# A change to a kernel

A Trainium2 kernel in Tile. Each change is traced through the code before it is run; then its result is given, and at the end why.

## The inputs

From the reference program:

~~~python
D_MODEL = 1024
BATCH = 1
SEQ = 512
DEPTH = 2
N_A_LAYERS = DEPTH // 2
N_B_LAYERS = DEPTH - N_A_LAYERS
SSM_GROUP = 16
SSM_GROUPS = D_MODEL // SSM_GROUP
SSM_STATE = 64
DT_MIN = 1e-3
DT_MAX = 1e-1
HEAD_DIM = 64
N_HEADS = D_MODEL // HEAD_DIM
DILATED_BRANCHES = ((128, 1), (512, 4), (2048, 16))
N_BRANCHES = len(DILATED_BRANCHES)
BRANCH_WIDTH = N_HEADS * HEAD_DIM
Q_WIDTH = N_BRANCHES * BRANCH_WIDTH
D_FF = 4 * D_MODEL
BLOCK = 128
EPS = 1e-6
NEG = -1e30
kernel_name = "yoco_s5_dilated_attn_hybrid"
_drawn_inputs = setup_inputs
def setup_inputs(seed: int = 0) -> dict:
    key = jax.random.key(seed)
    ks = jax.random.split(key, 24)
    f32 = jnp.float32
    def nrm(k, shape, std):
        return jax.random.normal(k, shape, f32) * std
    n_idx = jnp.arange(SSM_STATE, dtype=f32)
    gp = (N_A_LAYERS, SSM_GROUPS, SSM_STATE)
    return {
        "x": nrm(ks[0], (BATCH, SEQ, D_MODEL), 1.0),
        "c": nrm(ks[1], (BATCH, D_MODEL), 1.0),
        "ln_g": 1.0 + nrm(ks[2], (DEPTH, 2, D_MODEL), 0.02),
        "ada_w": nrm(ks[3], (DEPTH, 2, D_MODEL, 3 * D_MODEL), 0.5 * D_MODEL ** -0.5),
        "ada_b": nrm(ks[4], (DEPTH, 2, 3 * D_MODEL), 0.02),
        "ssm_lam_re": -0.5 + nrm(ks[5], gp, 0.01),
        "ssm_lam_im": math.pi * n_idx + nrm(ks[6], gp, 0.01),
        "ssm_log_dt": jax.random.uniform(ks[7], (N_A_LAYERS, SSM_GROUPS), f32, math.log(DT_MIN), math.log(DT_MAX)),
        "ssm_b_re": nrm(ks[8], gp + (SSM_GROUP,), (2 * SSM_GROUP) ** -0.5),
        "ssm_b_im": nrm(ks[9], gp + (SSM_GROUP,), (2 * SSM_GROUP) ** -0.5),
        "ssm_c_re": nrm(ks[10], (N_A_LAYERS, SSM_GROUPS, SSM_GROUP, SSM_STATE), 0.5),
        "ssm_c_im": nrm(ks[11], (N_A_LAYERS, SSM_GROUPS, SSM_GROUP, SSM_STATE), 0.5),
        "ssm_d": nrm(ks[12], (N_A_LAYERS, D_MODEL), 1.0),
        "ssm_w_glu": nrm(ks[13], (N_A_LAYERS, D_MODEL, 2 * D_MODEL), D_MODEL ** -0.5),
        "kv_g": 1.0 + nrm(ks[14], (D_MODEL,), 0.02),
        "kv_ada_w": nrm(ks[15], (D_MODEL, 2 * D_MODEL), 0.5 * D_MODEL ** -0.5),
        "kv_ada_b": nrm(ks[16], (2 * D_MODEL,), 0.02),
        "w_kv": nrm(ks[17], (D_MODEL, 2 * Q_WIDTH), D_MODEL ** -0.5),
        "attn_w_q": nrm(ks[18], (N_B_LAYERS, D_MODEL, Q_WIDTH), D_MODEL ** -0.5),
        "attn_w_o": nrm(ks[19], (N_B_LAYERS, BRANCH_WIDTH, D_MODEL), BRANCH_WIDTH ** -0.5),
        "mlp_w1": nrm(ks[20], (DEPTH, D_MODEL, D_FF), D_MODEL ** -0.5),
        "mlp_w2": nrm(ks[21], (DEPTH, D_FF, D_MODEL), D_FF ** -0.5),
        "final_g": 1.0 + nrm(ks[22], (D_MODEL,), 0.02),
    }
def setup_inputs(seed=0):
    import zlib
    import numpy as np
    out = dict(_drawn_inputs(seed))
    spreads = {}
    factors = {'ln_g': 4.254, 'ssm_lam_re': 8.0, 'kv_g': 8.0, 'kv_ada_b': 8.0, 'final_g': 2.835}
    for name, (base, spread) in spreads.items():
        noise = np.random.default_rng([zlib.crc32(name.encode()), seed]).standard_normal(out[name].shape)
        drawn = base * np.exp(spread * noise) if base else spread * noise
        out[name] = __import__('jax').numpy.asarray(drawn.astype(out[name].dtype))
    for name, factor in factors.items():
        out[name] = (out[name] * factor).astype(out[name].dtype)
    return out
~~~

## The kernel

This version passes the check below. Parts that the changes do not touch are left out, as marked.

~~~python
import math
from contextlib import ExitStack, contextmanager
import concourse.bass as bass
import concourse.tile as tile
from concourse import mybir
from concourse._compat import with_exitstack
F32 = mybir.dt.float32
F32R = mybir.dt.float32r
AF = mybir.ActivationFunctionType
ALU = mybir.AluOpType
P = 128
D = 1024
KT = D // P
T = 512
FF = 4 * D
L = 8
NC = T // L
GI = 32
EPS = 1e-6
MAGIC = 1.5 * 2.0 ** 23
TWO_PI_1 = 6.28125
TWO_PI_2 = 0.0019350051879882812
# ... lines 23 to 25 left out
TWO_PI = 6.283185
NEG = -1e30
C_ID = 0
C_ONE = 128
C_SWAP = 256
C_DK = 384
C_SG = 416
C_REP = 418
C_MSK = 546
C_BLK = 562
C_MOD = 566
C_IOTA = 598
C_N = 662
HALF = [slice(0, T // 2), slice(T // 2, T)]
M_W = [64 * (qb + 1) + (256 if qb else 128) for qb in range(4)]
def _constants():
# ... lines 42 to 64 left out
    for qb in range(4):
# ... lines 66 to 71 left out
        parts = [m2, m3, dist >= 0] + ([dist + P <= P] if qb else [])
        ms.append(np.where(np.concatenate(parts, 1), 0.0, NEG).astype(np.float32))
    return {"cst": c, "msk": np.concatenate(ms, 1)}
class Trunk:
    def __init__(self, ctx, tc, a, out):
        self.tc, self.nc, self.a, self.out = tc, tc.nc, a, out
        self.dbg = {}
        self.sb = ctx.enter_context(tc.tile_pool(name="sb", bufs=1))
        self.ps = ctx.enter_context(tc.tile_pool(name="ps", bufs=1, space=bass.MemoryType.PSUM))
        self.dram = ctx.enter_context(tc.tile_pool(name="dr", bufs=1, space=bass.MemoryType.DRAM))
        self.n = 0
    def t(self, shape, tag, bufs=1, dt=F32):
        self.n += 1
        return self.sb.tile(shape, dt, name=f"{tag}_{self.n}", tag=tag, bufs=bufs)
    def w(self, shape, dt=F32):
        return self.t(shape, "W", 13, dt)
    def hid(self, shape, dt=F32):
        return self.t(shape, "hid", 4, dt)
    def mm_ps(self):
        self.n += 1
        return self.ps.tile([P, 512], F32, name=f"mm{self.n}", tag="mm", bufs=4)
    def aux_ps(self):
        self.n += 1
        return self.ps.tile([P, 512], F32, name=f"aux{self.n}", tag="aux", bufs=4)
    def setup(self):
        nc, a = self.nc, self.a
        self.cst = self.t([P, C_N], "cst")
        nc.sync.dma_start(self.cst, a["cst"])
        self.ident = self.cst[:, C_ID:C_ID + P]
        self.ones = self.cst[:, C_ONE:C_ONE + P]
# ... lines 102 to 106 left out
        crow = self.t([KT, P], "vnat0")
        nc.sync.dma_start(crow, a["c"][0].rearrange("(k p) -> k p", p=P))
        pt = self.aux_ps()
        nc.tensor.transpose(pt[:, 0:KT], crow, self.ident[0:KT, 0:KT])
# ... lines 111 to 115 left out
        nc.vector.tensor_tensor(self.cs, pt[:, 0:KT], ex, ALU.mult)
        self.cb = self.t([P, KT, 32], "aacc")
        nc.gpsimd.tensor_copy(self.cb, self.cs.unsqueeze(2).broadcast_to([P, KT, 32]))
    def vectors_load(self):
        nc, a = self.nc, self.a
        rows = [("ln_g", a["ln_g"].rearrange("l n (k p) -> (l n k) p", p=P), 32),
                ("kv_g", a["kv_g"].rearrange("(k p) -> k p", p=P), 8),
                ("final_g", a["final_g"].rearrange("(k p) -> k p", p=P), 8),
                ("kv_b", a["kv_ada_b"].rearrange("(k p) -> k p", p=P), 16),
                ("ada_b", a["ada_b"].rearrange("l n (k p) -> (l n k) p", p=P), 96)]
        self.vec_rows = []
        for gi, grp in enumerate((rows[:4], rows[4:])):
            n = sum(r[2] for r in grp)
            nat = self.t([n, P], f"vnat{gi}")
            o = 0
            for _, ap, m in grp:
                nc.sync.dma_start(nat[o:o + m], ap)
                o += m
            self.vec_rows.append((grp, n, nat))
    def vectors(self):
        nc = self.nc
        self.vec = {}
        for gi, (grp, n, nat) in enumerate(self.vec_rows):
            pt = self.aux_ps()
            nc.tensor.transpose(pt[:, 0:n], nat, self.ident[0:n, 0:n])
            col = self.t([P, n], f"vcol{gi}")
            nc.scalar.copy(col, pt[:, 0:n])
            o = 0
            for name, _, m in grp:
                self.vec[name] = col[:, o:o + m]
                o += m
    def load_x(self):
        nc, a = self.nc, self.a
        xn = [self.hid([P, 4, 512]) for _ in range(2)]
        xv = a["x"][0].rearrange("(c i l) (s f) -> i s c l f", i=2, l=4, s=2)
        for i in range(2):
            for s in range(2):
                nc.sync.dma_start(xn[i][s * 64:(s + 1) * 64], xv[i, s])
        self.x_nat = xn
        self.h = [self.t([P, T], f"h{k}") for k in range(KT)]
    def norm_x(self):
        nc = self.nc
        xn = self.x_nat
        ss = self.t([P, L], "ss")
        junk = self.t([P, 512], "sqs")
        for l in range(L):
            nc.scalar.activation(junk, xn[l // 4][:, l % 4], AF.Square, accum_out=ss[:, l:l + 1])
        pt = self.aux_ps()
        nc.tensor.matmul(pt[:, 0:L], self.swap, ss, start=True, stop=True)
        self.rs = self.t([P, L], "rs")
        nc.scalar.activation(self.rs, pt[:, 0:L], AF.Sqrt, bias=self.eps, scale=1.0 / D)
        self.xg = [None] * 2
    def scale_x(self, hf):
        self.xg[hf] = self.w([P, 16, L, 16])
        for l in range(L):
            self.nc.scalar.activation(self.xg[hf][:, :, l], self.x_nat[l // 4][:, l % 4, hf * 256:(hf + 1) * 256]
                                      .rearrange("p (g c) -> p g c", c=16), AF.Identity, scale=self.rs[:, l:l + 1])
    def transpose_x(self, fts):
        nc = self.nc
        for ft in fts:
            for hb in range(2):
                pt = self.mm_ps().rearrange("p (r s c) -> p r s c", r=4, s=2)
                for r in range(4):
                    nc.tensor.transpose(pt[:, r], self.x_nat[hb][:, r, ft * P:(ft + 1) * P], self.ident)
                for s in range(2):
                    hv = self.h[ft + 4 * s].rearrange("p (c l) -> p l c", l=L)
                    nc.scalar.copy(hv[:, hb * 4:hb * 4 + 4], pt[:, :, s, :])
    def skip(self):
        nc = self.nc
        pt = self.aux_ps()
        nc.tensor.transpose(pt[0:32, 0:64], self.dn.rearrange("g e c -> g (e c)"), self.ident[0:64, 0:64])
        self.dT = self.t([32, 64], "dT")
        nc.scalar.copy(self.dT, pt[0:32, 0:64])
    def spread_vectors(self):
        nc = self.nc
        m = self.t([P, 3, KT], "ada0")
        nc.scalar.copy(m[:, 0:2].rearrange("p i k -> p (i k)"), self.vec["ada_b"][:, 0:16])
        nc.scalar.copy(m[:, 2], self.vec["ln_g"][:, 0:8])
        po = self.aux_ps()
        for j in range(8):
            nc.tensor.matmul(po[0:32, j * 24:(j + 1) * 24], self.cst[:, C_ID + j * 16:C_ID + (j + 2) * 16],
                             m.rearrange("p i k -> p (i k)"), start=True, stop=True)
        self.spread = self.t([32, 3, 4, 2, 8], "lam")
        for i in range(3):
            nc.scalar.copy(self.spread[:, i].rearrange("p f s j -> p j s f"),
                                  po[0:32, 0:192].rearrange("p (j i s f) -> p i j s f", i=3, j=8, s=2)[:, i])
    def ada_load(self, fts, tags):
        nc = self.nc
        w = self.a["ada_w"][0, 0].rearrange("(k p) (i s n) -> p k i s n", p=P, i=3, s=2)[:, :, 0:2, :,
                                                                                    fts[0] * P:(fts[-1] + 1) * P]
        n = len(fts) * P
        kk = 4 if n == P else 1
        tiles = []
        for j in range(KT // kk):
            if tags[j] is None:
                t = self.w([P, kk, 2, 2, n])
            else:
                t = self.t([P, kk, 2, 2, n], f"uz{tags[j]}")
            for k in range(kk):
                nc.sync.dma_start(t[:, k], w[:, j * kk + k])
                tiles.append(t[:, k])
        return tiles
    def ada_dot(self, pa, tiles, ks):
        nc = self.nc
        n = tiles[0].shape[-1]
        for k in ks:
            for j in range(4):
                nc.tensor.matmul(pa[j * 32:(j + 1) * 32, 0:n], self.cb[:, k], tiles[k][:, j // 2, j % 2],
                                 start=(k == 0), stop=(k == KT - 1), tile_position=(0, j * 32))
    def ada_first(self, fts, pa):
        nc = self.nc
        nf = len(fts)
        ng = nf * 8
        msk = self.cst[:, C_MSK:C_MSK + 16].unsqueeze(1).broadcast_to([P, ng, 16])
        sel = self.t([P, ng, 16], "vnat1" if nf == 1 else "sqs")
        nc.vector.tensor_tensor(sel, pa[:, 0:ng * 16].rearrange("p (g c) -> p g c", c=16), msk, ALU.mult)
        red = self.t([P, ng], f"red{nf}")
        nc.vector.tensor_reduce(red, sel, mybir.AxisListType.X, ALU.add)
        rep = self.cst[:, C_REP:C_REP + P]
        pm = self.aux_ps()
        sp = self.spread[:, :, fts[0]:fts[-1] + 1].rearrange("p i f s j -> p i (f s j)")
        for i in range(3):
            nc.tensor.matmul(pm[:, i * ng * 2:(i + 1) * ng * 2], rep[0:32], sp[:, i], start=(i == 0), stop=False)
        blk = self.cst[:, C_BLK:C_BLK + 4].rearrange("p (i s) -> p i s", i=2)
        rb = self.t([P, 2, nf, 2, 8], f"redb{nf}")
        for i in range(2):
            nc.vector.tensor_tensor(rb[:, i], red.rearrange("p (f g) -> p f g", f=nf).unsqueeze(2)
                                    .broadcast_to([P, nf, 2, 8]),
                                    blk[:, i].unsqueeze(1).unsqueeze(3).broadcast_to([P, nf, 2, 8]), ALU.mult)
        nc.tensor.matmul(pm[:, 0:ng * 4], rep, rb.rearrange("p i f s g -> p (i f s g)"), start=False, stop=True)
        m = self.t([P, 3, nf, 2, 8], f"mod{nf}")
        for i, ft in enumerate(fts):
            self.mod[ft] = m[:, :, i]
        def finish():
            nc.vector.tensor_copy(m.rearrange("p i f s g -> p (i f s g)"), pm[:, 0:ng * 6])
            nc.vector.scalar_tensor_tensor(m[:, 1], m[:, 1], 1.0, m[:, 2], ALU.add, ALU.mult)
        return finish
    def ssm_in_tr(self, ft):
        nc = self.nc
        self.unit[ft] = self.unit[ft] or {}
        self.unit[ft]["ups"] = []
        xg = self.xg[ft // 2]
        for hb in range(2):
            pt = self.mm_ps().rearrange("p (g x) -> p g x", g=4)
            for j in range(4):
                g = ft % 2 * 8 + hb * 4 + j
                nc.tensor.transpose(pt[:, j], xg[:, g].rearrange("p l c -> p (l c)"), self.ident)
            self.unit[ft]["ups"].append(pt)
    def ssm_in(self, ft, hbs):
        nc = self.nc
        u = self.unit[ft]
        ut = u["uu"][:, 0]
        for hb in hbs:
            pt = u["ups"][hb]
            if hb and ft > 1:
                for j in range(4):
                    for s in range(2):
                        sh, g = [self.mod[ft][:, i, s, 4 + j:5 + j] for i in range(2)]
                        cs = slice(s * NC, (s + 1) * NC)
                        nc.scalar.activation(ut[:, 4 + j, cs], pt[:, j, cs], AF.Identity, scale=g, bias=sh)
                continue
            sh, g = [self.mod[ft][:, i, :, hb * 4:hb * 4 + 4].rearrange("p s g -> p g s")
                     .unsqueeze(3).broadcast_to([P, 4, 2, NC]) for i in range(2)]
            uv = ut[:, hb * 4:hb * 4 + 4].rearrange("p g (s c) -> p g s c", s=2)
            nc.vector.tensor_tensor(uv, pt.rearrange("p g (s c) -> p g s c", s=2), g, ALU.mult)
            nc.vector.tensor_tensor(uv, uv, sh, ALU.add)
    def cmul(self, eng, outr, outi, ar, ai, br, bi, t1, t2):
        eng.tensor_tensor(outr, ar, br, ALU.mult)
        eng.tensor_tensor(t1, ai, bi, ALU.mult)
        eng.tensor_tensor(outi, ar, bi, ALU.mult)
        eng.tensor_tensor(t2, ai, br, ALU.mult)
        eng.tensor_tensor(outr, outr, t1, ALU.subtract)
        eng.tensor_tensor(outi, outi, t2, ALU.add)
    def pinned(self, *only):
        @contextmanager
        def cm():
            start = self.here()
            yield
            self.pin(start, *only)
        return cm()
    def here(self):
        return len(self.nc.cur_bb.bb.instructions)
    def pin(self, start, *only):
        nc = self.nc
        last = {}
        engines = [e.engine for e in only or (nc.tensor, nc.scalar, nc.vector, nc.gpsimd)]
        for i in nc.cur_bb.bb.instructions[start:]:
            if i.engine not in engines:
                continue
            if i.engine in last:
                self.after(i, last[i.engine])
            last[i.engine] = i
    def ssm_params(self):
        nc, a = self.nc, self.a
        v = nc.vector
        G = 64
        ld = self.t([G, 1], "ld")
        nc.sync.dma_start(ld, a["ssm_log_dt"][0].unsqueeze(1))
        lam = self.t([G, 2, G], "lam")
        nc.sync.dma_start(lam[:, 0], a["ssm_lam_re"][0])
        nc.sync.dma_start(lam[:, 1], a["ssm_lam_im"][0])
        lre, lim = lam[:, 0], lam[:, 1]
        bn = self.t([G, 2, 1024], "uz1")
        cn = self.t([G, 16, 2, G], "uz2")
        for i, nm in enumerate(("re", "im")):
            nc.sync.dma_start(bn[:, i], a["ssm_b_" + nm][0].rearrange("g n c -> g (n c)"))
        for i, nm in enumerate(("re", "im")):
            nc.sync.dma_start(cn[:, :, i], a["ssm_c_" + nm][0])
        dn = self.t([G, 2, 16], "dn")
        for e in range(2):
            nc.sync.dma_start(dn[:, e], a["ssm_d"][0].rearrange("(g c) -> g c", c=16))
        self.load_x()
        bz = self.t([P, 2, 528], "bz")
# ... lines 329 to 340 left out
        def two(y):
            return y.unsqueeze(1).broadcast_to([G, 2, G])
# ... lines 343 to 378 left out
        for vw, o, sgn in ((bn.rearrange("g i (n c) -> g c (i n)", c=16), bc[0], ((1, 1), (-1, 1))),
                           (cn.rearrange("g c i n -> g c (i n)"), bc[1], ((1, -1), (1, 1)))):
            for hb in range(2):
# ... lines 382 to 385 left out
                for j in range(2):
                    ov = o[:, j, :, hb * 8:hb * 8 + 8]
                    if j == 0 and sgn[j] == (1, 1):
                        nc.scalar.copy(ov, pv)
                        continue
                    for i in range(2):
                        od, pd = ov[i * 64:i * 64 + 64], pv[(i ^ j) * 64:(i ^ j) * 64 + 64]
# ... lines 393 to 398 left out
    def ssm_powers(self):
        nc = self.nc
        v = nc.vector
        pool = nc.gpsimd
        G = 64
        q, qx = self.q, self.qx
        pt = self.aux_ps().rearrange("p (i g) -> p i g", g=G)
        for i in range(6):
            nc.tensor.transpose(pt[:, i], q[:, i].rearrange("g s n -> g (s n)"), self.ident[0:G, 0:G])
        pw = self.w([P, 4, 8, G])
        pwr, pwi, pcr, pci = [pw[:, i] for i in range(4)]
        t1, t2, t3, t4 = [qx[:, 16 + 4 * i:20 + 4 * i] for i in range(4)]
        v.tensor_copy(pwr[:, 0], pt[:, 0])
        v.tensor_copy(pwi[:, 0], pt[:, 1])
        pc0 = pw[:, 0:2, 7]
        v.tensor_copy(pc0, pt[:, 4:6])
        rq = self.t([P, 2, GI], "rq")
        for s in range(2):
            rows = slice(s * 64, s * 64 + 64)
            v.tensor_copy(rq[rows], pt[rows, 2:4, s * GI:(s + 1) * GI])
        self.y8, self.r8 = rq[:, 0], rq[:, 1]
        self.cmul(v, pcr[:, 7], pci[:, 7], pc0[:, 0], pc0[:, 1], pwr[:, 0], pwi[:, 0], t3[:, 0], t4[:, 0])
        n = 1
        while n < 8:
            br = pwr[:, n - 1:n].broadcast_to([P, n, G])
            bi = pwi[:, n - 1:n].broadcast_to([P, n, G])
            lo, hi = slice(8 - 2 * n, 8 - n), slice(8 - n, 8)
            self.cmul(v, pcr[:, lo], pci[:, lo], pcr[:, hi], pci[:, hi], br, bi, t3[:, 0:n], t4[:, 0:n])
            m = min(n, 7 - n)
            self.cmul(pool, pwr[:, n:n + m], pwi[:, n:n + m], pwr[:, 0:m], pwi[:, 0:m], br[:, 0:m], bi[:, 0:m],
                      t1[:, 0:m], t2[:, 0:m])
            n *= 2
        self.pw = (pwr, pwi, pcr, pci, pc0[:, 0], pc0[:, 1])
    def ssm_turns(self):
        v = self.nc.vector
        er = self.hid([P, GI, NC])
        ei = self.hid([P, GI, NC])
        self.rot = (er, ei)
        c = self.cst[:, C_IOTA:C_IOTA + NC].unsqueeze(1).broadcast_to([P, GI, NC])
        v.tensor_tensor(er, c, self.y8.unsqueeze(2).broadcast_to([P, GI, NC]), ALU.mult)
        v.tensor_scalar(ei, er, MAGIC, None, ALU.add)
        v.scalar_tensor_tensor(er, ei, MAGIC, er, ALU.subtract, ALU.subtract)
    def ssm_rotation(self):
        act = self.nc.scalar.activation
        er, ei = self.rot
        act(ei, er, AF.Sin, scale=-TWO_PI)
        act(er, er, AF.Abs)
        act(er, er, AF.Sin, scale=-TWO_PI, bias=self.half_pi)
    def pw4(self, i, ft, s, n):
        g = s * GI + ft * 8
        return self.pw[i][:, 0:n, g:g + 8].rearrange("p l g -> p g l").unsqueeze(3).broadcast_to([P, 8, n, 16])
    def ch4(self, x, i, ft, s, n):
        g = s * GI + ft * 8
        return x[:, i, g:g + 8].unsqueeze(2).broadcast_to([P, 8, n, 16])
    def ssm_p_tiles(self, ft):
        u = self.unit[ft] = self.unit[ft] or {}
        u["pp"] = self.w([P, 16, 8, 16])
        u["zs"] = self.w([P, 4, 8, NC])
    def ssm_p(self, ft, s, eng, eng2=None):
        u = self.unit[ft]
        tz = u["zs"][:, 2 * s:2 * s + 2].rearrange("p i g c -> p (i g c)").rearrange("p (g l c) -> p g l c", g=8, c=16)
        for eng, g in ((eng, slice(0, 5)), (eng2, slice(5, 8))) if eng2 else ((eng, slice(0, 8)),):
            pp, tp = u["pp"][:, s * 8 + g.start:s * 8 + g.stop], tz[:, g]
            pr, pi, b1, b2 = [x[:, g] for x in (self.pw4(2, ft, s, 8), self.pw4(3, ft, s, 8),
                                               self.ch4(self.bT, 0, ft, s, 8), self.ch4(self.bT, 1, ft, s, 8))]
            eng.tensor_tensor(pp, pr, b1, ALU.mult)
            eng.tensor_tensor(tp, pi, b2, ALU.mult)
            eng.tensor_tensor(pp, pp, tp, ALU.add)
    def ssm_p_tr(self, ft, s):
        nc = self.nc
        u = self.unit[ft]
        if s == 0:
            u["pT"] = self.w([P, 16, P])
        for hb in (2 * s, 2 * s + 1):
            pt = self.aux_ps().rearrange("p (g x) -> p g x", g=4)
            for j in range(4):
                nc.tensor.transpose(pt[:, j], u["pp"][:, hb * 4 + j].rearrange("p l c -> p (l c)"), self.ident)
            nc.scalar.copy(u["pT"][:, hb * 4:hb * 4 + 4], pt)
    def ssm_q(self, ft, eng):
        nc = self.nc
        u = self.unit[ft] = self.unit[ft] or {}
        u["uu"] = (self.w if ft < 2 else self.hid)([P, 2, 8, P])
        q = u["q"] = self.t([P, 16, 8, 16], f"uz{(ft + 1) % 4}")
        fl = u["uu"][:, 1].rearrange("p g x -> p (g x)")
        for s in range(2):
            g = s * GI + ft * 8
            g8 = slice(s * 8, s * 8 + 8)
            nc.scalar.copy(q[:, g8, 0], self.cT[:, 0, g:g + 8])
            qs = q[:, g8, 1:8]
            tq = fl[:, 0:896].rearrange("p (g l c) -> p g l c", g=8, c=16)
            eng.tensor_tensor(qs, self.pw4(0, ft, s, 7), self.ch4(self.cT, 0, ft, s, 7), ALU.mult)
            eng.tensor_tensor(tq, self.pw4(1, ft, s, 7), self.ch4(self.cT, 1, ft, s, 7), ALU.mult)
            eng.tensor_tensor(qs, qs, tq, ALU.subtract)
        bz = u["bz"] = self.bz[ft % 2]
        for s in range(2):
            g = s * GI + ft * 8
            g8 = slice(s * 8, s * 8 + 8)
            b8 = bz[:, 0:512].rearrange("p (g x) -> p g x", x=32)[:, g8, 16:32]
            tb = fl[:, 896:1024].rearrange("p (g c) -> p g c", c=16)
            c0 = [self.pw[4 + i][:, g:g + 8].unsqueeze(2).broadcast_to([P, 8, 16]) for i in range(2)]
            eng.tensor_tensor(b8, c0[0], self.bT[:, 0, g:g + 8], ALU.mult)
            eng.tensor_tensor(tb, c0[1], self.bT[:, 1, g:g + 8], ALU.mult)
            eng.tensor_tensor(b8, b8, tb, ALU.add)
        dk = u["dk"] = self.t([32, 16, 32], "rstd", 2)
        for s in range(2):
            g = s * GI + ft * 8
            eng.tensor_tensor(dk[:, s * 8:s * 8 + 8], self.dT[:, g:g + 8].unsqueeze(2).broadcast_to([32, 8, 32]),
                              self.cst[0:32, C_DK:C_DK + 32].unsqueeze(1).broadcast_to([32, 8, 32]), ALU.mult)
    def ssm_k(self, ft):
        nc = self.nc
        u = self.unit[ft]
        bz, q, dk = u["bz"], u["q"], u["dk"]
        pk = self.aux_ps().rearrange("p (j x) -> p j x", j=4)
        for j in range(4):
            for i in range(3):
                for q_ in range(4):
                    g = j * 4 + q_
                    o = pk[q_ * 32:(q_ + 1) * 32, j]
                    if i == 0:
                        nc.tensor.matmul(o, bz[:, 32 * g + 16:32 * g + 48], q[:, g, 0:8].rearrange("p l c -> p (l c)"),
                                         start=True, stop=False)
                    elif i == 1:
                        nc.tensor.matmul(o[:, 16:], bz[:, 32 * g:32 * g + 32], q[:, g, 0:7].rearrange("p l c -> p (l c)"),
                                         start=False, stop=False)
                    else:
                        nc.tensor.matmul(o[:, 0:32], self.ident[0:32, 0:32], dk[:, g],
                                         start=False, stop=True, tile_position=(0, q_ * 32))
        u["pk"] = pk
    def ssm_k_copy(self, ft, rows=range(4)):
        nc = self.nc
        u = self.unit[ft]
        pk = u["pk"]
        mt = u["mt"] = self.mt[ft % 2]
        for a_ in rows:
            z0 = 2 * a_ * 16
            ar = slice(a_ * 32, (a_ + 1) * 32)
            for q_ in range(4):
                i = nc.scalar.copy(mt[ar, q_, :, z0:], pk[q_ * 32:(q_ + 1) * 32, :, 0:P - z0])
        self.act_mark = i.ins
    def ssm_rt(self, ft):
        nc = self.nc
        rt = self.unit[ft]["rt"] = self.t([P, 8, NC], "sqs")
        nc.scalar.copy(rt[:, :, 1:], self.r8[:, ft * 8:ft * 8 + 8].unsqueeze(2).broadcast_to([P, 8, NC - 1]))
        nc.gpsimd.memset(rt[:, :, 0], 0.0)
    def ssm_d(self, ft):
        nc = self.nc
        u = self.unit[ft]
        ut, pT = u["uu"][:, 0], u["pT"]
        pd = u["d"] = []
        for i in range(2):
            d = self.mm_ps().rearrange("p (g c) -> p g c", g=8)
            for gi in range(8):
                for s in range(2):
                    nc.tensor.matmul(d[s * 64:(s + 1) * 64, gi], pT[:, s * 8 + gi, i * 64:(i + 1) * 64],
                                     ut[:, gi, s * 64:(s + 1) * 64], start=True, stop=True)
            pd.append(d)
    def ssm_scan(self, ft, eng):
        nc = self.nc
        v = nc.vector
        u = self.unit[ft]
        gs = slice(ft * 8, ft * 8 + 8)
        er, ei = [x[:, gs] for x in self.rot]
        rt = u["rt"]
        dr, di = u["d"]
        zr, zi, wr, wi = [u["zs"][:, i] for i in range(4)]
        tm = self.t([P, 8, NC], "sg", 2)
        v.tensor_tensor(zr, dr, er, ALU.mult)
        v.tensor_tensor(zi, dr, ei, ALU.mult)
        v.tensor_tensor(tm, di, ei, ALU.mult)
        tn = self.t([P, 8, NC], "sg", 2)
        v.tensor_tensor(tn, di, er, ALU.mult)
        v.tensor_tensor(zr, zr, tm, ALU.add)
        v.tensor_tensor(zi, tn, zi, ALU.subtract)
        fl = "p g c -> p (g c)"
        for z, w in ((zr, wr), (zi, wi)):
            v.tensor_tensor_scan(w.rearrange(fl), rt.rearrange(fl), z.rearrange(fl), 0.0, ALU.mult, ALU.add)
        S = u["S"] = u["zs"][:, 0:2].rearrange("p i g c -> p (i g c)").rearrange("p (g s c) -> p g s c", s=2, c=NC)
        v.memset(S[:, :, :, 0], 0.0)
        n = NC - 1
        wr, wi, er, ei = [x[:, :, 0:n] for x in (wr, wi, er, ei)]
        for i, (a1, b1, op) in enumerate(((er, ei, ALU.subtract), (ei, er, ALU.add))):
            e = eng[i]
            ta, tb = [self.t([P, 8, NC], "sg" if e is v else "rstd", 2)[:, :, 0:n] for _ in range(2)]
            e.tensor_tensor(ta, wr, a1, ALU.mult)
            e.tensor_tensor(tb, wi, b1, ALU.mult)
            for s in range(2):
                rows = slice(s * 64, s * 64 + 64)
                self.mark = v.tensor_tensor(S[i * 64:i * 64 + 64, :, s, 1:], ta[rows], tb[rows], op).ins
# ... lines 587 to 605 left out
    def ssm_out_tr(self, ft):
        nc = self.nc
        y = self.unit[ft]["y"]
        eng = nc.gpsimd if ft in (1, 2) else nc.vector
        zz = self.unit[ft]["uu"][:, 1].rearrange("p g x -> p (g x)")
        z = [zz[:, s * T:(s + 1) * T] for s in range(2)]
        for hb in range(2):
            pt = self.aux_ps().rearrange("p (r s c) -> p r s c", r=4, s=2)
            for r in range(4):
                nc.tensor.transpose(pt[:, r], y[:, hb * 4 + r].rearrange("p g c -> p (g c)"), self.ident)
            for s in range(2):
                zv = z[s].rearrange("p (c l) -> p l c", l=L)
                nc.scalar.activation(zv[:, hb * 4:hb * 4 + 4], pt[:, :, s, :], AF.Gelu_apprx_tanh)
        uz = self.t([P, 4, T], f"uz{(ft + 1) % 4}", dt=F32R)
        for s in range(2):
            nc.scalar.copy(uz[:, 2 * s], z[s])
            self.z[ft + 4 * s] = (uz[:, 2 * s], uz[:, 2 * s + 1])
        def finish():
            for s in range(2):
                eng.tensor_tensor(uz[:, 2 * s + 1], z[s], uz[:, 2 * s].bitcast(F32), ALU.subtract)
        return finish
    def next_weights(self, depth=2):
        self.prefetch(depth + 1)
        return self.ready.pop(0)
    def prefetch(self, n, pool=()):
        while self.stream and len(self.ready) < n:
            p = pool[len(self.ready)] if pool else None
            self.ready.append(self.weights(self.stream.pop(0), p))
    def weight_stream(self):
# ... lines 635 to 649 left out
        return s
    def weights(self, aps, pool=None):
        nc = self.nc
        raw = self.w([P, KT, 256])
# ... lines 654 to 670 left out
    def linear(self, w, u, outs, order=range(KT)):
        for i, o in enumerate(outs):
            for _ in self.linear_steps([x[:, :, i * P:(i + 1) * P] for x in w], u, o, order):
                pass
    def linear_steps(self, w, u, o, order=range(KT), stop=True, start=True):
        nc = self.nc
        wh, wl = w
        for k in order:
            uh, ul = u[k]
            nc.tensor.matmul(o, wh[:, k], uh, start=(start and k == order[0]), stop=False)
            nc.tensor.matmul(o, wh[:, k], ul, start=False, stop=False)
            self.pe_mark = nc.tensor.matmul(o, wl[:, k], uh, start=False, stop=(stop and k == order[-1])).ins
            yield
    def side(self, n):
        ends, self.ends = self.ends, []
        for end in ends:
            end()
        for _ in range(min(n, len(self.jobs))):
            self.ends.append(self.jobs.pop(0)())
    def side_rest(self):
        while self.jobs or self.ends:
            self.side(1)
    def after(self, i, j):
        self.tc.add_manual_dep(
            i, j.name, mybir.DependencyInfo(mybir.DependencyClass.NoSync, mybir.DependencyReason.DATA), reason="order")
    def h_add(self, k, src, gate, stats, cs=slice(0, T)):
        nc = self.nc
        self.mark = nc.vector.scalar_tensor_tensor(self.h[k][:, cs], src[:, cs], gate[:, k:k + 1], self.h[k][:, cs],
                                                   ALU.mult, ALU.add).ins
        if stats:
            self.square(k, cs)
    def square(self, k, cs):
        nc = self.nc
        if k == KT - 1:
            self.sq_last = self.t([P, T // 2], "aacc")
            nc.scalar.activation(self.sq_last, self.h[k][:, cs], AF.Square)
            return
        if k == 0:
            self.sq = self.t([P, T], "sqs")
        t = self.t([P, T], "sg", 2) if k else self.sq
        nc.scalar.activation(t[:, cs], self.h[k][:, cs], AF.Square)
        if k:
            nc.vector.tensor_tensor(self.sq[:, cs], self.sq[:, cs], t[:, cs], ALU.add)
    def last_pair(self, wts, u, post):
        ps = [self.mm_ps(), self.mm_ps()]
        self.pin_start = self.here()
        for half in range(2):
            cs = HALF[half]
            uc = [(x[:, cs], y[:, cs]) for x, y in u]
            for j in range(2):
                for k, _ in enumerate(self.linear_steps(wts[j], uc, ps[j][:, cs])):
                    if half and j and k in (0, 4):
                        self.pump()
                post(j, ps, cs)
            self.pending += self.rstd(half)
    def pair(self, wt):
        return [[x[:, :, j * P:(j + 1) * P] for x in wt] for j in range(2)]
    def pump(self):
        if self.pending:
            self.pending.pop(0)()
    def pumped(self):
        while self.pending:
            self.pump()
        self.pin(self.pin_start, self.nc.tensor)
    def glu(self, gate):
        nc = self.nc
        u = [self.z[k] for k in range(KT)]
        def post(ob, ps, sg, cs=slice(0, T)):
            nc.vector.tensor_tensor(sg[:, cs], ps[:, cs], sg[:, cs], ALU.mult)
            self.h_add(ob, sg, gate, True, cs)
        def sigmoid(pg, tag="sg"):
            sg = self.t([P, T], tag, 2)
            nc.scalar.activation(sg, pg, AF.Sigmoid)
            return sg
        held = []
# ... lines 746 to 759 left out
        sg = []
# ... lines 761 to 768 left out
        pa = self.aux_ps()
# ... lines 770 to 772 left out
        def columns():
            for tb in range(2):
                for i, x in enumerate(sq):
                    nc.tensor.matmul(pa[:, 256 + tb:257 + tb], x[:, tb * P:(tb + 1) * P], self.ones[:, 0:1],
                                     start=(i == 0), stop=(i == 1))
            nc.scalar.activation(r, pa[:, 256:258], AF.Sqrt, bias=self.eps, scale=1.0 / D)
            self.dve_pump = nc.vector.reciprocal(r, r).ins
        def spread():
            for tb in range(2):
                nc.tensor.matmul(pa[:, tb * P:(tb + 1) * P], r[:, tb:tb + 1].broadcast_to([P, P]), self.ident,
                                 start=True, stop=True)
        return [columns] if self.columns_only else [columns, spread]
    def gain(self, g, scale, tag):
        o = self.t([P, KT], tag)
        self.nc.vector.scalar_tensor_tensor(o, scale, 1.0, g, ALU.add, ALU.mult)
        return o
    def u_parts(self, tiles):
        return [(tiles[k % 4][:, k // 4 * 2], tiles[k % 4][:, k // 4 * 2 + 1]) for k in range(KT)]
    def modulate(self, g, shift, u, half, share=False):
        nc = self.nc
        cs = HALF[half]
        for k in range(KT):
# ... lines 795 to 803 left out
            if share and k % 2:
                nc.scalar.activation(t, t, AF.Identity, bias=shift[:, k:k + 1])
                nc.scalar.copy(uh, t)
                nc.gpsimd.tensor_tensor(ul, t, uh.bitcast(F32), ALU.subtract)
                continue
            nc.scalar.activation(uh, t, AF.Identity, bias=shift[:, k:k + 1])
            nc.vector.scalar_tensor_tensor(ul, t, shift[:, k:k + 1], uh.bitcast(F32), ALU.add, ALU.subtract)
    def some(self, steps, n=99):
        for _ in range(n):
            next(steps, None)
    def uz_tiles(self):
        return [self.t([P, 4, T], f"uz{k}", dt=F32R) for k in range(4)]
    def hid_tiles(self):
        return [self.hid([P, 4, T], F32R) for _ in range(4)]
    def mlp(self, layer, ada, gate):
# ... lines 819 to 822 left out
        for q in range(4):
            hu = self.u_parts(self.uz_tiles())
            def act(f, ps):
                rl = self.t([P, T], "sg", 2)
                nc.scalar.activation(rl, ps, AF.Relu)
                nc.scalar.activation(hu[f][0], rl, AF.Square)
                nc.vector.tensor_tensor(rl, rl, rl, ALU.mult)
                nc.vector.tensor_tensor(hu[f][1], rl, hu[f][0].bitcast(F32), ALU.subtract)
# ... lines 831 to 859 left out
            for c in range(4):
                wt = self.next_weights(0 if q == 3 and c == 3 else 2)
                if q == 3 and c == 3:
                    self.prefetch(2)
                    self.last_pair(self.pair(wt), hu, lambda j, ps, cs: self.h_add(6 + j, ps[j], gate, True, cs))
                    continue
                ps = [self.mm_ps(), self.mm_ps()]
                self.linear(wt, hu, ps)
# ... lines 868 to 870 left out
    def masks(self):
        nc = self.nc
        self.msk = self.t([P, sum(M_W)], "bz", dt=mybir.dt.bfloat16)
        m = self.w([P, sum(M_W)])
        nc.sync.dma_start(m, self.a["msk"])
        nc.gpsimd.tensor_copy(self.msk, m)
    def attn_scores(self, pair, u, kq):
# ... lines 878 to 880 left out
        W = M_W[qb]
# ... lines 882 to 900 left out
        nc.vector.tensor_scalar(st[:, 1:2], st[:, 0:1], -0.125, None, ALU.mult)
        p = self.t([P, T], "sg", 2)
        nc.scalar.activation(p[:, 0:W], ps[:, 0:W], AF.Exp, bias=st[:, 1:2], scale=0.125, accum_out=st[:, 2:3])
        nc.vector.reciprocal(st[:, 3:4], st[:, 2:3])
# ... lines 905 to 938 left out
    def attention(self, adaq, adakv, gate):
# ... lines 940 to 945 left out
        hs = self.dram.tile([KT, P, T], F32, name="h_spill")
        for k in range(KT):
            nc.sync.dma_start(hs[k], self.h[k])
        ow = [None] * KT
        kqs, vs, oparts = [None] * KT, [None] * 4, []
        def proj_v(quad):
            vs[quad] = []
            for b in range(3):
# ... lines 954 to 958 left out
                for half in range(2):
# ... lines 960 to 966 left out
                    for j, k in order:
# ... lines 968 to 974 left out
                        for x in ukv[k]:
                            us.append(x[:, tb * P:(tb + 1) * P] if b == 0 else
                                      x.rearrange("p (j r) -> p r j", r=4)[:, tb])
                        wh, wl = wt[0][:, k], wt[1][:, k]
# ... lines 979 to 984 left out
                    if first and half:
                        for i in range(2):
                            self.some(self.modulate(gq, adaq[:, 0:8], uq, i))
                vs[quad].append(vt)
        def proj_kq(pair):
            ta = self.w([P, 4, T])
# ... lines 991 to 1007 left out
        def split_o(k):
            if not uo:
                self.uo_tiles = self.uz_tiles()
            oh, ol = [self.uo_tiles[k % 4][:, k // 4 * 2 + i] for i in range(2)]
            nc.scalar.copy(oh, ow[k])
            nc.vector.tensor_tensor(ol, ow[k], oh.bitcast(F32), ALU.subtract)
            uo.append((oh, ol))
        def out_part():
            while ow[KT - 2] is None:
                yield None
            for k in range(KT - 1):
                split_o(k)
            for c in range(2):
                wt = self.next_weights(2)
                for j in range(2 - c):
                    ps = self.mm_ps()
                    w = (wt[0][:, :, j * P:j * P + P], wt[1][:, :, j * P:j * P + P])
                    for _ in self.linear_steps(w, uo, ps, range(KT - 1), False):
                        yield 0.64
                    oparts.append((w, ps))
                if c == 1:
                    oparts.append(((wt[0][:, :, P:], wt[1][:, :, P:]), None))
        def feed():
            for pair in range(KT):
                if pair % 2 == 0:
                    yield from proj_v(pair // 2)
                yield from proj_kq(pair)
            yield from out_part()
        steps = feed()
        state = [0.0]
        def fill(t):
            state[0] += t
            while state[0] > 0:
                c = next(steps, None)
                if c is None:
                    state[0] = 0.0
                    return
                state[0] -= c
        KQ, V = 6 * 8 * 0.64, 12 * 8 * 0.327
# ... lines 1047 to 1072 left out
                        def turn_back(qb=u // 2, on=on, po=po, pair=pair):
                            nc.tensor.transpose(po[:, qb * P:(qb + 1) * P], on, self.ident)
                            if qb == 3:
                                o = ow[pair] = self.t([P, T], f"h{pair}")
                                nc.vector.tensor_copy(o.rearrange("p (b i r) -> p b r i", b=4, r=4),
                                                      po.rearrange("p (b r i) -> p b r i", b=4, r=4))
# ... lines 1079 to 1082 left out
        for k in range(KT):
            nc.sync.dma_start(self.h[k], hs[k])
        for m in range(4):
            w, ps = oparts[m]
            part = ps is not None
            if not part:
                ps = self.mm_ps()
# ... lines 1090 to 1100 left out
    def final(self):
# ... lines 1102 to 1104 left out
        for k in range(KT):
            if k % 4 == 0:
                ft = self.w([P, 4, T])
            f.append(ft[:, k % 4])
        for half in range(2):
            cs = HALF[half]
            for k in range(KT):
                nc.scalar.activation(f[k][:, cs], self.h[k][:, cs], AF.Identity, scale=g[:, k:k + 1])
            for tb in range(2):
                ts = slice((half * 2 + tb) * P, (half * 2 + tb + 1) * P)
                o = self.w([P, D])
                for hf in range(2):
# ... lines 1117 to 1125 left out
                    else:
                        nc.vector.tensor_scalar(ov, pt, r, None, ALU.mult)
                nc.sync.dma_start(self.out[0, ts], o)
    def ada_jobs(self, w, ncols, b, tag, shared=(1, 3)):
        nc = self.nc
# ... lines 1131 to 1133 left out
        def job(c0):
            raw = self.w([P, KT, 256])
            nc.sync.dma_start(raw, w[:, c0:c0 + 256].rearrange("(k p) n -> p k n", p=P))
            if c0 // 256 % 4 in shared:
                nc.gpsimd.tensor_tensor(raw, raw, self.cs.unsqueeze(2).broadcast_to([P, KT, 256]), ALU.mult)
# ... lines 1139 to 1143 left out
                i = nc.vector.tensor_scalar(acc, raw[:, 0], self.cs[:, 0:1], None, ALU.mult)
                if not self.jobs_started:
                    self.jobs_started = True
                    self.after(i.ins, self.mark)
                for k in range(1, KT):
                    nc.vector.scalar_tensor_tensor(acc, raw[:, k], self.cs[:, k:k + 1], acc, ALU.mult, ALU.add)
            def tail():
                i = nc.vector.transpose(tr, acc)
                if tr is not raw[:, 0] and self.mark is not None:
                    self.after(i.ins, self.mark)
                nc.vector.tensor_reduce(part[:, c0 // 32:c0 // 32 + 8], tr.rearrange("p (n i) -> p n i", i=32),
                                        mybir.AxisListType.X, ALU.add)
                if c0 + 256 == ncols:
                    self.ends.append(finish)
            return tail
        def finish():
            pa = self.aux_ps()
            pv = part.rearrange("p (k c) -> p c k", c=4)
            for c in range(4):
                i = nc.tensor.matmul(pa[c * 32:(c + 1) * 32, 0:nk], self.cst[:, C_MOD:C_MOD + 32], pv[:, c],
                                     start=True, stop=True, tile_position=(0, c * 32))
                if c == 0 and self.pe_mark is not None:
                    self.after(i.ins, self.pe_mark)
            nc.vector.tensor_tensor(o, pa[:, 0:nk], b, ALU.add)
        for c0 in range(0, ncols, 256):
            self.jobs.append(lambda c0=c0: job(c0))
        return o
    def ssm(self, pool, dve):
        self.mod = [None] * 4
        self.vectors_load()
        w0 = self.ada_load([0], (0, 3))
        w1 = self.ada_load([1, 2, 3], (2, 0, 3, 0, 3, 0, 3, 0))
        d0, d1 = self.aux_ps(), self.aux_ps()
        self.ssm_powers()
        self.ada_dot(d0, w0, range(KT))
        self.ssm_p_tiles(0)
        self.norm_x()
        self.vectors()
        self.skip()
        self.ssm_q(0, pool)
        self.spread_vectors()
        self.ssm_p(0, 0, dve)
        self.ssm_p_tr(0, 0)
        self.nc.vector.reciprocal(self.rs, self.rs)
        mod_end = self.ada_first([0], d0)
        self.ssm_p(0, 1, dve)
        self.scale_x(0)
        self.ssm_p_tr(0, 1)
        self.ada_dot(d1, w1, range(0, 2))
        self.ssm_in_tr(0)
        self.ada_dot(d1, w1, range(2, 4))
        self.ssm_turns()
        mod_end()
        self.ssm_rt(0)
        self.ssm_rotation()
        self.ssm_q(1, pool)
        pe = ((pool,), (pool,), (pool,))
        for n in range(4):
            self.ssm_in(n, (0,) if n > 1 else (0, 1))
            self.ssm_d(n)
            if n == 0:
                self.scale_x(1)
                self.ada_dot(d1, w1, range(4, 8))
                self.transpose_x(range(4))
            if n == 3:
                self.ssm_k_copy(2)
                self.ssm_k_copy(3, (0, 1))
            if n:
                self.ssm_out(n - 1)
            if n == 3:
                self.ssm_k_copy(3, (2, 3))
            if n < 3:
                self.ssm_p_tiles(n + 1)
                self.ssm_p(n + 1, 0, dve)
                self.ssm_p_tr(n + 1, 0)
            self.ssm_scan(n, (dve, dve if n < 3 else pool))
            if n:
                end = self.ssm_out_tr(n - 1)
            if n < 3:
                self.ssm_k(n)
                if n == 0:
                    mod_end = self.ada_first([1, 2, 3], d1)
                self.ssm_in_tr(n + 1)
                self.ssm_p(n + 1, 1, *pe[n])
                if n < 2:
                    self.ssm_q(n + 2, pool)
                if n:
                    self.ssm_in(n + 1, (1,))
                if n == 2:
                    self.ssm_k(3)
            if n == 0:
                mod_end()
            else:
                end()
            if n < 3:
                self.ssm_p_tr(n + 1, 1)
                self.ssm_rt(n + 1)
            if n < 2:
                self.ssm_k_copy(n)
        self.ssm_out(3)
        self.ssm_out_tr(3)()
    def run(self):
        nc, a = self.nc, self.a
        stop = getattr(self, "stop", None)
        self.jobs_started = False
        self.jobs, self.ends, self.mark, self.pe_mark, self.pending = [], [], None, None, []
        self.r, self.rcol, self.columns_only = [None] * 2, [None] * 2, False
        self.stream, self.ready = self.weight_stream(), []
        self.setup()
        self.z = [None] * KT
        self.unit = [None] * 4
        pool, dve = nc.gpsimd, nc.vector
        self.ssm_params()
        with self.pinned():
            self.ssm(pool, dve)
        ab = self.vec["ada_b"]
        def ada(n, gate):
            c0, c1 = (2, 3) if gate else (0, 2)
            return self.ada_jobs(a["ada_w"][n // 2, n % 2][:, c0 * D:c1 * D], (c1 - c0) * D,
                                 ab[:, n * 24 + c0 * 8:n * 24 + c1 * 8], f"ada{n}{c0}")
# ... lines 1264 to 1270 left out
        self.side_rest()
        gates.append(ada(1, True))
        adakv = self.ada_jobs(a["kv_ada_w"], 2 * D, self.vec["kv_b"], "adakv")
        ada2 = ada(2, False)
        gates.append(ada(2, True))
        ada3 = ada(3, False)
        gates.append(ada(3, True))
        self.mlp(0, ada1, gates[1])
        if stop == "h2":
# ... lines 1280 to 1291 left out
def trunk_kernel(ctx, tc, a, out):
    Trunk(ctx, tc, a, out).run()
_INS = ["x", "c", "ln_g", "ada_w", "ada_b", "ssm_lam_re", "ssm_lam_im", "ssm_log_dt", "ssm_b_re", "ssm_b_im",
        "ssm_c_re", "ssm_c_im", "ssm_d", "ssm_w_glu", "kv_g", "kv_ada_w", "kv_ada_b", "w_kv",
        "attn_w_q", "attn_w_o", "mlp_w1", "mlp_w2", "final_g"]
def kernel(**inputs):
# ... lines 1298 to 1306 left out
    for name, value in given.items():
        v = _np.ascontiguousarray(value)
        arrays[f"in_{name}_dram"] = v
        args[name] = nc.dram_tensor(f"in_{name}_dram", v.shape, _mybir.dt.from_np(v.dtype),
                                    kind="ExternalInput").ap()
    out = nc.dram_tensor("out_0_dram", (1, T, D), F32, kind="ExternalOutput").ap()
# ... lines 1313 to 1317 left out
~~~

## The check

Each version is built for the chip and then run in the instruction-level simulator with its race detector on. The run must end, and the outputs must be finite and agree with the reference within bounds. A version can fail by a data race, a semaphore race, a deadlock, NaN or inf, wrong values, a read of memory that it has not written, or a refusal by the build. The simulator fills memory that was never written with NaN and refuses most reads of bytes that still belong to an earlier tile. Tile gives a tile its slot at its first write; tiles of one tag take their slots in the order in which the code first writes them, while other ready work may be reordered; a deadlock over slots is found when the kernel is built. The race detector takes semaphore waits and drains, with what follows from them, as order. Queue order serves between TensorE's matmuls and transposes, except in the row-tile case below; on another engine it does not order a compute instruction's write after an earlier compute instruction's read, whatever the distance. It also counts as data races, when nothing orders them, two engines on one PSUM bank and 32-partition quadrant, reads included; two matmuls from different row tiles of one tiling mode into one bank and quadrant; and two Pool instructions in which different Q7 cores both read or both write the same 16 partitions, the cores being counted from each operand's start partition. A wait on an engine's compute instruction covers its earlier compute instructions. Most reads of SBUF or PSUM bytes last written under another tensor's name are refused, padding included.

## Change 1, to the kernel above

~~~diff
--- before.py
+++ after.py
@@ -152,7 +152,6 @@
             for s in range(2):
                 nc.sync.dma_start(xn[i][s * 64:(s + 1) * 64], xv[i, s])
         self.x_nat = xn
-        self.h = [self.t([P, T], f"h{k}") for k in range(KT)]
     def norm_x(self):
         nc = self.nc
         xn = self.x_nat
@@ -170,9 +169,10 @@
         for l in range(L):
             self.nc.scalar.activation(self.xg[hf][:, :, l], self.x_nat[l // 4][:, l % 4, hf * 256:(hf + 1) * 256]
                                       .rearrange("p (g c) -> p g c", c=16), AF.Identity, scale=self.rs[:, l:l + 1])
-    def transpose_x(self, fts):
-        nc = self.nc
-        for ft in fts:
+    def transpose_x(self):
+        nc = self.nc
+        self.h = [self.t([P, T], f"h{k}") for k in range(KT)]
+        for ft in range(4):
             for hb in range(2):
                 pt = self.mm_ps().rearrange("p (r s c) -> p r s c", r=4, s=2)
                 for r in range(4):
@@ -207,20 +207,23 @@
         kk = 4 if n == P else 1
         tiles = []
         for j in range(KT // kk):
-            if tags[j] is None:
-                t = self.w([P, kk, 2, 2, n])
-            else:
-                t = self.t([P, kk, 2, 2, n], f"uz{tags[j]}")
+            if tags[j] == "h":
+                t = [self.t([P, T], f"h{j % 2 * 4 + i}")[:, 0:n] for i in range(4)]
+                tiles.append(t)
+                for i in range(4):
+                    nc.sync.dma_start(t[i], w[:, j, i // 2, i % 2])
+                continue
+            t = self.t([P, kk, 2, 2, n], tags[j])
             for k in range(kk):
                 nc.sync.dma_start(t[:, k], w[:, j * kk + k])
-                tiles.append(t[:, k])
+                tiles.append([t[:, k, i // 2, i % 2] for i in range(4)])
         return tiles
     def ada_dot(self, pa, tiles, ks):
         nc = self.nc
-        n = tiles[0].shape[-1]
+        n = tiles[0][0].shape[-1]
         for k in ks:
             for j in range(4):
-                nc.tensor.matmul(pa[j * 32:(j + 1) * 32, 0:n], self.cb[:, k], tiles[k][:, j // 2, j % 2],
+                nc.tensor.matmul(pa[j * 32:(j + 1) * 32, 0:n], self.cb[:, k], tiles[k][j],
                                  start=(k == 0), stop=(k == KT - 1), tile_position=(0, j * 32))
     def ada_first(self, fts, pa):
         nc = self.nc
@@ -1171,8 +1174,8 @@
     def ssm(self, pool, dve):
         self.mod = [None] * 4
         self.vectors_load()
-        w0 = self.ada_load([0], (0, 3))
-        w1 = self.ada_load([1, 2, 3], (2, 0, 3, 0, 3, 0, 3, 0))
+        w0 = self.ada_load([0], ("uz0", "uz3"))
+        w1 = self.ada_load([1, 2, 3], ("uz2", "h", "h", "uz0", "uz3", "h", "h", "uz0"))
         d0, d1 = self.aux_ps(), self.aux_ps()
         self.ssm_powers()
         self.ada_dot(d0, w0, range(KT))
@@ -1191,20 +1194,17 @@
         self.ssm_p_tr(0, 1)
         self.ada_dot(d1, w1, range(0, 2))
         self.ssm_in_tr(0)
-        self.ada_dot(d1, w1, range(2, 4))
+        self.ada_dot(d1, w1, range(2, 5))
         self.ssm_turns()
         mod_end()
+        self.scale_x(1)
         self.ssm_rt(0)
         self.ssm_rotation()
         self.ssm_q(1, pool)
-        pe = ((pool,), (pool,), (pool,))
+        split = ((dve,), (pool,), (dve, pool))
         for n in range(4):
             self.ssm_in(n, (0,) if n > 1 else (0, 1))
             self.ssm_d(n)
-            if n == 0:
-                self.scale_x(1)
-                self.ada_dot(d1, w1, range(4, 8))
-                self.transpose_x(range(4))
             if n == 3:
                 self.ssm_k_copy(2)
                 self.ssm_k_copy(3, (0, 1))
@@ -1215,16 +1215,22 @@
             if n < 3:
                 self.ssm_p_tiles(n + 1)
                 self.ssm_p(n + 1, 0, dve)
+                if n == 0:
+                    self.ada_dot(d1, w1, range(5, 8))
+                    mod_end = self.ada_first([1, 2, 3], d1)
                 self.ssm_p_tr(n + 1, 0)
             self.ssm_scan(n, (dve, dve if n < 3 else pool))
             if n:
                 end = self.ssm_out_tr(n - 1)
             if n < 3:
+                if n == 0:
+                    self.ssm_in_tr(1)
                 self.ssm_k(n)
+                if n:
+                    self.ssm_in_tr(n + 1)
                 if n == 0:
-                    mod_end = self.ada_first([1, 2, 3], d1)
-                self.ssm_in_tr(n + 1)
-                self.ssm_p(n + 1, 1, *pe[n])
+                    self.transpose_x()
+                self.ssm_p(n + 1, 1, *split[n])
                 if n < 2:
                     self.ssm_q(n + 2, pool)
                 if n:
~~~

### Trace

1. The diff, hunk by hunk.
 - `load_x` no longer makes `self.h` (tags h0..h7, one buffer each).
 - `transpose_x` takes no list, makes `self.h` itself and loops over four feature tiles.
 - `ada_load` takes full tag names. For "h" it makes four [P, T] tiles sliced to n columns; its list items become lists of four APs.
 - `ada_dot` indexes `tiles[k][j]`.
 - `ssm` has new tags for w1. `ada_dot` on d1 is split as 0-1, 2-4, 5-7, and `scale_x(1)` runs before `ssm_rt(0)`.
 - Inside n=0, the last `ada_dot` and `ada_first([1, 2, 3], d1)` move ahead of `ssm_p_tr(1, 0)` and `ssm_scan(0)`. `ssm_in_tr(1)` moves before `ssm_k(0)`, and `transpose_x` after it.
 - `pe` becomes `split`, with dve, pool, and dve plus pool.

2. Shapes of the new loads. For fts [1, 2, 3], n = 384 and kk = 1, so `tags[j]` runs over j = 0..7. At j=1, `j % 2 * 4 + i` gives h4..h7; j=2 gives h0..h3; j=5 gives h4..h7; j=6 gives h0..h3. The source `w[:, j, i // 2, i % 2]` is [P, 384], and the target is `[:, 0:384]` of a 512-wide tile. In `ada_dot`, the old index `[:, j // 2, j % 2]` equals the new list item i=j. Same data, legal moving operand, 384 fp32 columns in one bank. For w0, kk = 4 and two tags are read, j=0,1; that list holds eight entries.

3. Can the weight slots wait in a circle? The h4..h7 load of j=5 needs j=1 released, by `range(0, 2)`. The j=6 load needs j=2, released by `range(2, 5)`. uz0 runs w0[0..3], then j=3, then j=7, and the j=3 matmuls are also in `range(2, 5)`. uz3 runs w0[4..7], then j=4. Every release stands on TensorE before the matmuls that need the next load: k=5,6,7 come last. These DMAs sit on sync, which `pinned()` does not order. `self.h` is first written in `transpose_x`, after k=7. `ssm_q(1)` takes uz2 after w1[0] is read, `ssm_q(2)` takes uz3 after k=4, and `ssm_q(3)` takes uz0 after k=7. No circle here.

4. hid, four slots: x_nat twice, er, ei. `ssm_q(2)` makes its `uu` from hid and needs an x_nat tile released. The readers `scale_x(1)` and `transpose_x()` both stand before `ssm_q(n + 2, pool)` at n=0. This order holds.

5. PSUM "mm", four slots. `ssm_in_tr(0)` takes two and `ssm_in(0)` frees them; `ssm_d(0)` takes two and `ssm_scan(0)` frees them. `ssm_in_tr(1)` takes two and keeps them until `ssm_in(1)`. `transpose_x` takes eight tiles in turn through the two that the scan frees, each freed by the scalar copies. The scan precedes them in DVE order, so mm itself causes no circle.

6. PSUM "aux", four slots. At n=0 the live tiles are d1 until `sel` is computed, pm of `ada_first`, two of `ssm_p_tr(1, 0)`, then pk. d1 is released by the DVE multiply into `sel`, so at most pm, pk and two transposes are live together. That fits provided the multiply into `sel` can run.

7. Can it run? In `ada_first`, `sel = self.t([P, ng, 16], "vnat1" if nf == 1 else "sqs")`. With three feature tiles, nf = 3, so the tag is "sqs", and `t` defaults to `bufs=1`. Who else writes "sqs" in this stretch? `norm_x` makes `junk` there, finished long before. Then `ssm_rt(0)` does `self.t([P, 8, NC], "sqs")`, written by a scalar copy and `nc.gpsimd.memset(rt[:, :, 0], 0.0)`. That call stays before the loop in the new text.

8. When is that rt last read? In `ssm_scan(0)`, `v.tensor_tensor_scan(w.rearrange(fl), rt.rearrange(fl), ...)`, twice, on DVE. In the old order `ada_first([1, 2, 3], d1)` stood after `ssm_scan(0)`, so "sqs" went junk, rt0 (scan done), sel, rt1. In the new order the first writes are junk, rt0, sel, rt1, but the sel write now precedes the scan that reads rt0.

9. Does anything let the scan go first? `self.ssm(pool, dve)` runs under `with self.pinned():`, and `pin` calls `self.after(i, last[i.engine])` for each instruction of tensor, scalar, vector and gpsimd. Both the sel multiply, `nc.vector.tensor_tensor(sel, pa[...], msk, ALU.mult)`, and the scan are on vector. The scan therefore follows the multiply. The multiply is sel's first write and needs the only "sqs" slot, which rt0 releases only after all its accessors, the scan included. The cycle is multiply, release of rt0, scan, multiply. No second slot exists, and no timing alters it.

10. Remaining places. `scale_x(1)` takes one "W" slot (of 13) earlier: in the printed code pw, pp0, zs0, pT0, xg0, uu0 and xg1 make seven, then uu1, pp1, zs1 make ten, and pT1 eleven, with pp0 and pT0 released before pT1; tiles of left-out lines are not counted, so likely no shortage at n=0. `self.rs` is ready, since its reciprocal precedes `scale_x(0)`. `split[2]` = (dve, pool) fills `eng2`, giving g 0..4 and 5..7 on disjoint columns of pp and tz. Both engines are SBUF-only there, which is legal. `ssm_out`, `rstd` and parts of `ssm_params` are left out, but none of them changes the tag or place of rt0 or sel.

11. Weighing. The weight loads, hid, mm and W orders close. The "sqs" cycle is certain on every schedule, because the two ends are fixed by one slot and by pinned DVE order. It arises at slot assignment in the build, before any value is computed. The forecast is a deadlock found when the kernel is built.

Verdict before the run: it deadlocks (chance of passing: 3 in 100).

### Result

The version deadlocked.

~~~text
DeadlockException: Deadlock detected!
Tile sqs_97_590 (needed by I-591, InstTensorTensor from kernel.py::234) is waiting for a slot of tag 'sqs' of pool 'sb' (bufs=1); all of that tag's slots are held by sqs_89_510.
Tile hid_130_765 (needed by I-769, InstTensorTensor from kernel.py::493) is waiting for a slot of tag 'hid' of pool 'sb' (bufs=4); all of that tag's slots are held by hid_14_95, hid_15_96, hid_86_494, hid_87_495.
If the tiles on a line above must be live at the same time, raise bufs= for their tag or give some of them another tag.
  line 1319, in kernel: with _tile.TileContext(nc, schedule_with_timeline_sim=True) as tc:
~~~

## Trying a fix

Steps 7 to 9 found it: `sqs_97_590`, needed by I-591, is the three-tile `sel`; its holder `sqs_89_510` is rt0, which the pinned later scan must still read. The `hid` line, I-769, is `ssm_q(2)` waiting behind that stop. `sel` needs storage that rt0 does not hold.

~~~diff
--- before.py
+++ after.py
@@ -231,5 +231,5 @@
         ng = nf * 8
         msk = self.cst[:, C_MSK:C_MSK + 16].unsqueeze(1).broadcast_to([P, ng, 16])
-        sel = self.t([P, ng, 16], "vnat1" if nf == 1 else "sqs")
+        sel = self.t([P, ng, 16], "vnat1") if nf == 1 else self.t([P, ng, 16], "sg", 2)
         nc.vector.tensor_tensor(sel, pa[:, 0:ng * 16].rearrange("p (g c) -> p g c", c=16), msk, ALU.mult)
         red = self.t([P, ng], f"red{nf}")
~~~

`sel` now takes an `sg` slot before `ssm_scan(0)` writes `tm` and `tn`, and the next vector instruction of `ada_first`, the reduction, reads it last. Its 384 columns fit the 512-column slots, so no space is added. The `hid` wait should clear once the scan frees the mm banks for `transpose_x`. The risks are a left-out user of `sg` and a second fault among the moved PSUM and weight tiles, whose printed orders appear to close. Chance of passing: 87 in 100.

The patched version passed the check.

The pass confirms that `sel` in "sg" removes the slot cycle and that the "hid" wait was its consequence; the patched version was not run on a chip. The patch cures the fault and gives up no part of the change. `tm` and `tn` now share the two "sg" slots with `sel`, whose reader already stands before them on vector. The moved calls and the h-tag loads passed together, so none is proven alone.

## Why change 1 failed

With one buffer, a tile's first write waits for every use of the tile that holds the slot, so no such use may be ordered behind that write. The single buffer is the default of `t`; the order comes from `pin`, which chains vector instructions as written. Before the change `ada_first([1, 2, 3], d1)` stood after `ssm_scan(0)`, so `rt` had been read by then.

On a chip. The build stops while the instructions are being ordered, so no program exists and nothing reaches a chip.

The trace in hindsight. Steps 7 to 9 decided it and hold: one "sqs" buffer, the scan of `rt` written after `sel`, and the pinned vector order. Recounted, the 384 columns, the eight transpose tiles and the eleven "W" tiles agree with the printed code. Step 10 says of left-out parts, `ssm_out` and `rstd` among them, that "none of them changes the tag or place of rt0 or sel"; that rested on unseen lines, and the message bears it out. Step 1 says that the last `ada_dot` moves ahead of `ssm_p_tr(1, 0)` and `ssm_scan(0)`; it already stood ahead of both, and moves later, behind `ssm_p(1, 0)`. Step 5 puts the scan ahead of the transposes "in DVE order", but `transpose_x` has no vector instruction; its tiles wait for the scan's reads of `d`, and those reads need nothing from `transpose_x`. Step 4 held the "hid" order sound. The patched version keeps that order and passes. Its pass also bears out the h-tag weight loads and the split `ssm_p`, together with the rest of the change.

To carry over. When a call is moved across another under pinned engine order, list each tag that it writes and, where the tag has one buffer, find the tile whose slot it will take, the tag's tile first written just before it. Check that no use of that tile is ordered behind the new first write, on the same engine or through another.
